# A change to a kernel

A Trainium2 kernel in raw Bass. Each change is traced through the code before it is run; then its result is given, and at the end why.

## The inputs

From the reference program:

~~~python
D_MODEL = 1024
BATCH = 1
SEQ = 256
DEPTH = 4
N_MIXERS = 3
N_SSD = (DEPTH + 2) // 3
N_SC = (DEPTH + 1) // 3
N_NA = DEPTH // 3
SSD_EXPAND = 2
SSD_D_INNER = SSD_EXPAND * D_MODEL
SSD_HEAD_DIM = 64
SSD_HEADS = SSD_D_INNER // SSD_HEAD_DIM
SSD_GROUPS = 8
SSD_STATE = 128
SSD_CONV = 5
SSD_CHUNK = 128
SSD_CONV_DIM = SSD_D_INNER + 2 * SSD_GROUPS * SSD_STATE
SSD_IN_DIM = SSD_D_INNER + SSD_CONV_DIM + 2 * SSD_HEADS
DT_MIN = 1e-3
DT_MAX = 1e-1
SC_CONV = 3
GRID_W = 64
NA_HEADS = 16
NA_HEAD_DIM = D_MODEL // NA_HEADS
NA_WIN_ROWS = 8
NA_WIN_COLS = 16
NA_QCOL_BLOCK = 16
NA_KEY_COLS = NA_QCOL_BLOCK + NA_WIN_COLS
FFN_DIM = 4 * D_MODEL
EPS = 1e-5
kernel_name = 'hybrid_ssd_shortconv_natten_encoder'
~~~

The reference program's inputs, by name, type and shape:

~~~text
x: float32 [1, 256, 1024]
ln_mix_g: float32 [4, 1024]
ln_mix_b: float32 [4, 1024]
ln_ffn_g: float32 [4, 1024]
ln_ffn_b: float32 [4, 1024]
ffn_w_in: float32 [4, 1024, 4096]
ffn_w_out: float32 [4, 4096, 1024]
ssd_w_in: float32 [2, 1024, 6208]
ssd_conv_w: float32 [2, 5, 4096]
ssd_conv_b: float32 [2, 4096]
ssd_dt_bias: float32 [2, 2, 32]
ssd_a_log: float32 [2, 2, 32]
ssd_d: float32 [2, 32]
ssd_norm_w: float32 [2, 2048]
ssd_w_out: float32 [2, 2048, 1024]
sc_w_in: float32 [1, 1024, 3072]
sc_conv_w: float32 [1, 3, 1024]
sc_w_out: float32 [1, 1024, 1024]
na_w_qkv: float32 [1, 1024, 3072]
na_rpb: float32 [1, 16, 15, 31]
na_w_out: float32 [1, 1024, 1024]
~~~

## The kernel

This version passes the check below. Parts that the changes do not touch are left out, as marked.

~~~python
from contextlib import ExitStack
import concourse.bass as bass
from concourse import mybir
F32 = mybir.dt.float32
F32R = mybir.dt.float32r
ALU = mybir.AluOpType
ACT = mybir.ActivationFunctionType
AX = mybir.AxisListType
P = 128
D = 1024
SEQ = 256
NT = SEQ // P
KT = D // P
DEPTH = 4
ALPHA = (2.0 * DEPTH) ** 0.25
EPS = 1e-5
FFN = 4 * D
DI = 2 * D
HD = 64
HEADS = DI // HD
G = 8
NST = 128
HPG = HEADS // G
TAPS = 5
CONV_DIM = DI + 2 * G * NST
CT = CONV_DIM // P
GW = DI // G
SC_TAPS = 3
GRID_W = 64
ROWS = SEQ // GRID_W
NAH = 16
NAD = D // NAH
WIN_R, WIN_C = 8, 16
RPB_R, RPB_C = 2 * WIN_R - 1, 2 * WIN_C - 1
BLOCK_HEADS = 4
QCOLS = GRID_W // 2
KCOLS = 40
KEYS = ROWS * KCOLS
WINDOW = (ROWS - 1) * RPB_C + KCOLS
WINDOW_PAD = 136
WINDOW_BUFS = 3
UNIT = 2048
COLS = UNIT // KT
RAW = 6
SPLIT = 5
ACTS = 4
HEAD_UNITS = 3
MLP_LAG = 4
SUMMED_APART = ("ssd",)
SPLIT_AT_NORMS = {"ffn": (1, 2, 3), "conv": (2, 3, 3), "attn": (3, 3, 3), "ssd": (1, 1, 1)}
HIGH_AT_TURNS = {"ffn": (2, 3), "conv": (3, 3), "attn": (3, 3)}
WIDE_FROM = 5
WIDE = FFN // COLS - WIDE_FROM
E_SIZE = 3072
E_SLOT = 2 * HPG * SEQ
TINY = 2.0e-38
GONE = -3.0e38
LAYERS = [("ssd", 0), ("conv", 0), ("attn", 0), ("ssd", 1)]
QKV_ORDER = ("vqk", "qkv")
def plan_units(layers):
    units, subs = [], []
    def add(names, kind, j, b):
        names[(kind, b)] = len(units)
        units.append((kind, j, b))
    for i, (kind, j) in enumerate(layers):
        names = {}
        if kind == "ssd":
            for g in range(G + 2):
                if g == 0 and j:
                    add(names, "dt", j, 0)
                if g < G - 1 and g != 1:
                    add(names, "z", j, g)
                if g == 0:
                    add(names, "z", j, 1)
                if g == 0 and not j:
                    add(names, "dt", j, 0)
                if g < G:
                    add(names, "bc", j, g)
                    add(names, "x", j, g)
                if g == G - 1:
                    add(names, "z", j, g)
                if g >= 2:
                    add(names, "so", j, g - 2)
        elif kind == "conv":
            for b in range(4):
                for what in ("cc", "ch", "cb"):
                    add(names, what, j, b)
                if b == 2:
                    add(names, "co", j, 0)
            for b in range(1, 4):
                add(names, "co", j, b)
        else:
            for b in range(4):
                for what in QKV_ORDER[b > 0]:
                    add(names, what, j, b)
            for b in range(4):
                add(names, "no", j, b)
        subs.append((kind, j, names))
        names = {}
        for b in range(FFN // COLS + MLP_LAG):
            if b < FFN // COLS:
                add(names, "fi", i, b)
            if b >= MLP_LAG:
                add(names, "fo", i, b - MLP_LAG)
        subs.append(("ffn", i, names))
    return units, subs
PAIRS = NAH // 2
def attention_order():
    halves = [(what, b, part) for b in range(1, 4) for what in QKV_ORDER[1] for part in range(2)]
    plan = [[halves.pop(0) for _ in range(3)] for _ in range(6)]
    return plan + [[("no", b, part) for part in range(2)] for b in range(2)]
ATT_DENSE = attention_order()
def silu_count(kind, m):
    order = ("bc", "x", "z") if m % G == G - 1 else ("z", "bc", "x")
    if m % G == 0 and kind != "z":
        return 3 * m + 2 + order.index(kind)
    if m % G == 1:
        return 3 * m + {"z": -1, "bc": 2, "x": 3}[kind]
    return 3 * m + 1 + order.index(kind)
def build(nc, x, ln_mix_g, ln_mix_b, ln_ffn_g, ln_ffn_b, ffn_w_in, ffn_w_out, ssd_w_in, ssd_conv_w,
          ssd_conv_b, ssd_dt_bias, ssd_a_log, ssd_d, ssd_norm_w, ssd_w_out, sc_w_in, sc_conv_w,
          sc_w_out, na_w_qkv, na_rpb, na_w_out, out):
    units, subs = plan_units(LAYERS)
    n_ssd = ssd_w_in.shape[0]
    def weight_parts(u):
        kind, j, b = units[u]
        def cols(w, c0, n):
            return w[j].rearrange("(k p) n -> p k n", p=P)[:, :, c0:c0 + n]
# ... lines 129 to 136 left out
        if kind in start:
# ... lines 138 to 141 left out
    with ExitStack() as ctx:
        def sb(name, shape, dt=F32):
            return ctx.enter_context(nc.sbuf_tensor(name, shape, dt))
        def sem(name):
            return ctx.enter_context(nc.semaphore(name))
# ... lines 147 to 154 left out
        E = sb("E", [P, 2, E_SIZE])
# ... lines 156 to 161 left out
        conv = sb("conv", [P, 2, 2, SEQ])
# ... lines 163 to 191 left out
        rows_dram = nc.dram_tensor("cumsum_dram", [n_ssd, 2 * HEADS, SEQ], F32, kind="Internal").ap()
        Y = [[ctx.enter_context(nc.psum_tensor(f"y{t}{n}", [P, 512], F32)) for n in range(2)] for t in range(NT)]
        A = [ctx.enter_context(nc.psum_tensor(f"acc{n}", [P, 512], F32)) for n in range(2)]
        I = [ctx.enter_context(nc.psum_tensor(f"inner{n}", [P, 512], F32)) for n in range(2)]
# ... lines 196 to 209 left out
        ln_out, xt_turned = sem("ln_out"), sem("xt_turned")
        xt_high, xt_low = sem("xt_high"), sem("xt_low")
        op_turned, op_high, op_low = sem("op_turned"), sem("op_high"), sem("op_low")
        relu_done, square_done = sem("relu_done"), sem("square_done")
        mlp_part, mlp_summed = sem("mlp_part"), sem("mlp_summed")
        dt_biased, dt_exp = sem("dt_biased"), sem("dt_exp")
        dt_copied, dt_turned = sem("dt_copied"), sem("dt_turned")
        a_steps, cs_acc, cs_copied, ncs_done = sem("a_steps"), sem("cs_acc"), sem("cs_copied"), sem("ncs_done")
        cs_turned, cs_rows = sem("cs_turned"), sem("cs_rows")
        pad_filled, first_tap, taps_done = sem("pad_filled"), sem("first_tap"), sem("taps_done")
        tanh_done, silu_done = sem("tanh_done"), sem("silu_done")
        xs_turned, xs_copied = sem("xs_turned"), sem("xs_copied")
        xs_scaled, xs_skip = sem("xs_scaled"), sem("xs_skip")
        dt_floor, dt_log, ends_done = sem("dt_floor"), sem("dt_log"), sem("ends_done")
        e_shifted, e_exp, e_joined, cb_ready, g_done = sem("e_shifted"), sem("e_exp"), sem("e_joined"), sem("cb_ready"), sem("g_done")
        cb_copied, own_done = sem("cb_copied"), sem("own_done")
        off_ready, off_scaled, off_added = sem("off_ready"), sem("off_scaled"), sem("off_added")
        yg_ready, y_added, gated = sem("yg_ready"), sem("y_added"), sem("gated")
        msq_done, rms_done, scaled = sem("msq_done"), sem("rms_done"), sem("scaled")
        sc_c, sc_prod, sc_gated = sem("sc_c"), sem("sc_prod"), sem("sc_gated")
        sc_tokens, sc_turned = sem("sc_tokens"), sem("sc_turned")
        qkv_done = sem("qkv_done")
        s_ready, s_biased, s_max, p_done = sem("s_ready"), sem("s_biased"), sem("s_max"), sem("p_done")
        pt_ready, pt_done, o_ready = sem("pt_ready"), sem("pt_done"), sem("o_ready")
        o_half_high, o_half_low = sem("o_half_high"), sem("o_half_low")
        bias_done, prob_zeroed, p_scale = sem("bias_done"), sem("prob_zeroed"), sem("p_scale")
        act_step, dve_step, pool_step = sem("act_step"), sem("dve_step"), sem("pool_step")
        def f(ap):
            return ap.bitcast(F32)
        def spread(ap, dims):
            return bass.AP(ap.tensor, ap.offset, [list(ap.ap[0])] + dims)
        def views(base):
            return base.rearrange("p (a b) -> p a b", a=2)
        flat = E[:, :, :].rearrange("p a b -> p (a b)")
        bias_all = flat[:, 0:NAH * 2 * KEYS].rearrange("p (h e) -> p h e", h=NAH)
        w0 = NAH * 2 * KEYS
        windows = flat[:, w0:w0 + WINDOW_BUFS * 2 * WINDOW_PAD].rearrange("p (n z e) -> p n z e", n=WINDOW_BUFS, z=2)
        w0 += WINDOW_BUFS * 2 * WINDOW_PAD
        win_mask = flat[:, w0:w0 + 2 * KCOLS].rearrange("p (z e) -> p z e", z=2)
        score_b = [th[:, n, 0:2 * KEYS] for n in range(2)]
        prob_b = [xsT[:, n, :, :].rearrange("p a b -> p (a b)") for n in range(2)]
        probT_b = [conv[:, n, :, :].rearrange("p a b -> p (a b)") for n in range(2)]
        col0 = (GRID_W - KCOLS, 0)
        xs_end, xs_own = tri_a[:, 2, :], tri_b[:, 2, :]
        def decay_slot(n):
            return flat[:, (n % 2) * E_SLOT:(n % 2 + 1) * E_SLOT]
        e0 = 2 * E_SLOT
        cross = [flat[:, e0 + n * SEQ:e0 + (n + 1) * SEQ] for n in range(2)]
        e0 += 2 * SEQ
        y_off = flat[:, e0:e0 + 512]
        e0 += 512
        diag_out = flat[:, e0:e0 + P]
        def gate_of(m):
            return flat[:, (m - 1) % 2 * E_SLOT:(m - 1) % 2 * E_SLOT + 512] if m % G == G - 1 else gate[:, :]
        n_par_dmas = (6, (n_ssd - 1) * 6 + 1)
        out_units = [u for u, (kind, _, _) in enumerate(units) if kind in ("so", "co", "no", "fo")]
        in_units = [u for u in range(len(units)) if u not in out_units]
        extra = [names[("fi", HEAD_UNITS - 1) if kind == "ffn" else ("z", 1)] for kind, _, names in subs if kind in ("ffn", "ssd")]
        wide = [u for u in in_units if units[u][0] == "fi" and units[u][2] >= WIDE_FROM]
        wide_of = {}
        acc_of = {u: A[k % 2] for k, u in enumerate(u for u in in_units if u not in extra and u not in wide)}
        acc_of.update({u: Y[0][0] for u in extra})
        inner_of = {}
        last_unit = [max(names.values()) for _, _, names in subs]
        block = ctx.enter_context(nc.Block())
        def load_parameters(engine, j, landed):
            engine.dma_start(ssd_rows[:, j, 0:TAPS, :],
                             ssd_conv_w[j].rearrange("a (c p) -> c a p", p=P)).then_inc(landed, 16)
            engine.dma_start(ssd_rows[:, j, TAPS, :],
                             ssd_conv_b[j].rearrange("(c p) -> c p", p=P)).then_inc(landed, 16)
            engine.dma_start(ssd_rows[0:DI // P, j, TAPS + 1, :],
                             ssd_norm_w[j].rearrange("(c p) -> c p", p=P)).then_inc(landed, 16)
            engine.dma_start(dt_bias[:, j, :], ssd_dt_bias[j:j + 1].rearrange("a b c -> a (b c)")
                             .to_broadcast([P, 2 * HEADS])).then_inc(landed, 16)
            engine.dma_start(a_neg[:, j, :], ssd_a_log[j:j + 1].rearrange("a b c -> a (b c)")
                             .to_broadcast([P, 2 * HEADS])).then_inc(landed, 16)
            engine.dma_start(skip[:, j, :], ssd_d[j:j + 1].to_broadcast([P, HEADS])).then_inc(landed, 16)
        @block.sync
        def _(sp):
            sp.dma_start(xs[:, 0, :], x[0, 0:P, :]).then_inc(x_landed[0], 16)
            for u in range(len(units)):
                if u == 1:
                    sp.dma_start(xs[:, 1, :], x[0, P:2 * P, :]).then_inc(x_landed[1], 16)
                    sp.wait_ge(x_landed[0], 16)
                if u == 3:
                    load_parameters(sp, 0, par_landed[0])
                parts, k, n = weight_parts(u)
                if u >= RAW:
                    sp.wait_ge(w_used, u - RAW + 1)
                dst = raw[:, u % RAW, 0:k * n].rearrange("p (k n) -> p k n", k=k)
                if len(parts) == 1:
                    src = parts[0][0]
                    sp.dma_start(dst[:, 0:k // 2, :], src[:, 0:k // 2, :]).then_inc(raw_landed[u % RAW], 16)
                    sp.dma_start(dst[:, k // 2:k, :], src[:, k // 2:k, :]).then_inc(raw_landed[u % RAW], 16)
                else:
                    for src, c0, c1 in parts:
                        sp.dma_start(dst[:, :, c0:c1], src).then_inc(raw_landed[u % RAW], 16)
            last = len(subs) - 1
            for t in range(NT):
                for c in range(2):
                    sp.wait_ge(ln_out, 4 * last + 2 * t + c + 1)
                    sp.dma_start(out[0, t * P:(t + 1) * P, c * 512:(c + 1) * 512],
                                 xs[:, t, c * 512:(c + 1) * 512]).then_inc(out_stored, 16)
            sp.wait_ge(out_stored, 2 * 16 * NT)
        @block.gpsimd
        def _(pool):
            step = [0]
            def own(ins):
                ins.then_inc(pool_step, 1)
                step[0] += 1
                pool.wait_ge(pool_step, step[0])
            own(nc.gpsimd.memset(ident[:, :], 0.0))
            own(nc.gpsimd.affine_select(out=ident[:, :], in_=ident[:, :], compare_op=ALU.not_equal, fill=1.0,
                                        base=0, pattern=[[-1, P]], channel_multiplier=1))
            nc.gpsimd.memset(half_neg[:, :], -0.5).then_inc(consts, 1)
# ... lines 325 to 345 left out
            def ln_power(s):
                for t in range(NT):
                    pool.wait_ge(var_done, 2 * s + t + 1)
                    nc.gpsimd.tensor_tensor(small[:, 2 + t:3 + t], small[:, t:t + 1], half_neg[:, 0:1],
                                            ALU.pow).then_inc(rstd_done, 1)
            for s, (kind, j, names) in enumerate(subs):
                load_gain_bias(s)
                if kind == "ssd":
                    first = group[0]
                    rows = rows_dram[j]
# ... lines 356 to 364 left out
                    def times_heads(dst, n, factors):
                        shape = [[GW, NT], [HD, HPG], [1, HD]]
                        return nc.gpsimd.tensor_tensor(spread(dst, shape), spread(tri_b[:, n % 2, :], shape),
                                                       factors, ALU.mult)
                    def scale_xs(g):
                        n = first + g
                        pool.wait_ge(xs_copied, n + 1)
                        if n:
                            pool.wait_ge(off_ready, n)
                        times_heads(xs_end, n, spread(to_end[:, 0, g * HPG:(g + 1) * HPG],
                                                      [[HEADS, NT], [1, HPG], [0, HD]])).then_inc(xs_scaled, 1)
                    def rms_power(g):
                        n = first + g
                        pool.wait_ge(msq_done, n + 1)
                        own(nc.gpsimd.tensor_scalar(small[:, 6:8], small[:, 4:6], 1.0 / GW, EPS, ALU.mult, ALU.add))
                        nc.gpsimd.tensor_tensor(small[:, 8:10], small[:, 6:8], half_neg[:, :], ALU.pow).then_inc(rms_done, 1)
# ... lines 381 to 395 left out
                    group[0] += G
                if s + 3 < len(subs) and subs[s + 3][0] == "attn":
                    zero = prob_b[0]
                    for n in range(2):
# ... lines 400 to 435 left out
        def _(pe):
# ... lines 437 to 439 left out
            def take(bank, freed_by):
                if bank in freed:
                    pe.wait_ge(*freed[bank])
                freed[bank] = freed_by
            def acc_bank(freed_by):
                k = acc_count[0] % 2
                acc_count[0] += 1
                take(("a", k), freed_by)
                return A[k]
            def inner_bank(key, freed_by, ring=(("i", 0), ("i", 1))):
                kind, k = ring[inn_count[0] % len(ring)]
                inn_count[0] += 1
                take((kind, k), freed_by)
                inner_of[key] = {"i": I, "a": A, "y": [Y[t][c] for t in range(NT) for c in range(2)]}[kind][k]
                return inner_of[key]
            def bank_at(where, key, freed_by):
                take(where, freed_by)
                kind, k = where
                inner_of[key] = {"i": I, "a": A, "y": [Y[t][c] for t in range(NT) for c in range(2)]}[kind][k]
                return inner_of[key]
            def weights(u):
                pe.wait_ge(w_high_done, u + 1)
                pe.wait_ge(w_low_done, u + 1)
                return w_high[:, u % SPLIT, :], w_low[:, u % RAW, :]
            def x_half(s, t, half):
                pe.wait_ge(xt_high, 4 * s + 2 * t + half + 1)
                pe.wait_ge(xt_low, 4 * s + 2 * t + half + 1)
# ... lines 467 to 527 left out
            def turn_dt():
                pe.wait_ge(dt_copied, 1)
                bank = inner_bank("dt", (dt_biased, 1))
                for t in range(NT):
                    mm = nc.tensor.transpose(bank[:, t * 2 * HEADS:(t + 1) * 2 * HEADS], csT[:, t * P:(t + 1) * P],
                                             ident[0:2 * HEADS, 0:2 * HEADS])
                mm.then_inc(dt_turned, 1)
            def used(mm):
                mm.then_inc(w_used, 1)
            FORM = {"bc": features, "x": features, "z": tokens, "dt": tokens, "fi": features, "cb": features,
# ... lines 538 to 583 left out
            def out_half(s, u, part, first):
                mm = out_part(s, u, n["opu"], first, False, [part])
                if part:
                    mm.then_inc(w_used, 1)
                    n["opu"] += 1
# ... lines 589 to 600 left out
            def early_turn(s):
                return 0 < s < len(subs) and subs[s - 1][0] in ("ffn", "conv")
            def head_units(s, us):
                banks = {}
                inside = subs[s][0] != "attn"
                for t in range(NT):
                    if not (inside if t else early_turn(s)):
# ... lines 608 to 662 left out
            def turn_ssd_parameters(j):
                pe.wait_ge(par_landed[j], 16 * n_par_dmas[j])
                bank = inner_bank(("par", j), (par_done, 2 * (j + 1)))
                for q in range(TAPS + 2):
                    rows = CT if q <= TAPS else DI // P
                    mm = nc.tensor.transpose(bank[:, q * CT:q * CT + rows], ssd_rows[0:rows, j, q, :], ident[0:rows, 0:rows])
                mm.then_inc(par_turned, 1)
            def turn_conv_parameters():
                pe.wait_ge(consts, 2)
                bank = inner_bank(("par", n_ssd), (par_done, 2 * n_ssd + 1))
                for q in range(SC_TAPS):
                    mm = nc.tensor.transpose(bank[:, q * KT:(q + 1) * KT], sc_rows[:, q, :], ident[0:KT, 0:KT])
                mm.then_inc(par_turned, 1)
            for s, (kind, j, names) in enumerate(subs):
                if kind == "ffn":
                    last = FFN // COLS - 1
                    head_units(s, [names[("fi", b)] for b in range(HEAD_UNITS)])
# ... lines 680 to 698 left out
                elif kind == "ssd":
# ... lines 700 to 716 left out
                    def cumsum():
# ... lines 718 to 720 left out
                        H = HEADS
# ... lines 722 to 726 left out
                    def cumsum_rows():
                        pe.wait_ge(cs_copied, n0 // G + 1)
                        bank = inner_bank(("cs_rows", j), (cs_rows, n0 // G + 1))
                        for t in range(NT):
                            mm = nc.tensor.transpose(bank[0:2 * HEADS, t * P:(t + 1) * P], cs[:, t, :], ident[:, :])
                        mm.then_inc(cs_turned, 1)
# ... lines 733 to 864 left out
                else:
# ... lines 866 to 904 left out
                    def dense(plan):
                        for what, blk, part in plan:
                            if what == "no":
                                out_half(s, names[(what, blk)], part, blk == 0)
                            else:
                                project_half(names[(what, blk)], part, banks)
# ... lines 911 to 924 left out
                    out_half(s, names[("no", 2)], 1, False)
                    tail(s, [names[("no", 3)]])
                if kind != "ssd":
                    n["op"] += FFN // COLS if kind == "ffn" else 4
        def in_token_order(bank):
            ap = bank[:, :]
            return bass.AP(ap.tensor, ap.offset + SEQ - 1, [list(ap.ap[0]), [-QCOLS, ROWS], [-P, 2], [-1, QCOLS]])
        def by_grid(operand):
            return operand.rearrange("p (r z c) -> p r z c", r=ROWS, z=2)
        def tap(j, q, ct):
            return ssd_par[:, j, q, ct:ct + 1]
        def channel_tiles(kind, g):
            return (2 * g, 2 * g + 1) if kind == "x" else (2 * G + g, 3 * G + g)
        @block.scalar
        def _(act):
            n = dict.fromkeys(["split", "step", "op", "turned", "grp", "conv", "th", "mlp", "norm"], 0)
            def split_to(last):
                while n["split"] <= min(last, len(units) - 1):
                    u = n["split"]
                    n["split"] += 1
                    _, k, c = weight_parts(u)
                    act.wait_ge(raw_landed[u % RAW], 32 * (u // RAW + 1))
                    if u >= SPLIT:
                        act.wait_ge(w_used, u - SPLIT + 1)
                    c0 = 0
                    if u == 0:
                        c0 = k * c // 2
                        nc.scalar.activation(w_high[:, 0, 0:c0], raw[:, 0, 0:c0], ACT.Copy).then_inc(first_high, 1)
                    nc.scalar.activation(w_high[:, u % SPLIT, c0:k * c], raw[:, u % RAW, c0:k * c],
                                         ACT.Copy).then_inc(w_high_done, 1)
            def finished(u):
                act.wait_ge(w_used, u + 1)
                return acc_of.get(u)
            def result(u):
                split_to(u + 4)
                return finished(u)
            def operand(o):
                if o >= ACTS:
                    act.wait_ge(w_used, out_units[o - ACTS] + 1)
                return opT[:, o % ACTS, 0, :, :]
            def sum_squares(s, t):
                n["norm"] += 1
                act.wait_ge(mean_known, n["norm"])
                for c in range(2):
                    ins = nc.scalar.activation((sq, gate)[c][:, :], xs[:, t, c * 512:(c + 1) * 512], ACT.Square, scale=D ** -0.5,
                                               bias=moments[:, 2:3], accum_out=moments[:, 4 + c:5 + c])
                ins.then_inc(squares_summed, 1)
            def operand_high(o, ready, count):
                act.wait_ge(ready, count)
                nc.scalar.activation(operand(o), conv[:, o % 2, :, :], ACT.Copy).then_inc(op_high, 1)
            for s, (kind, j, names) in enumerate(subs):
                for t in range(NT):
                    if s and subs[s - 1][0] in SUMMED_APART:
                        split_to(last_unit[s - 1] + 2 + t)
                        sum_squares(s - 1, t)
                        split_to(last_unit[s - 1] + 3)
                    elif s:
                        split_to(last_unit[s - 1] + HIGH_AT_TURNS[subs[s - 1][0]][t])
                    for half in range(2):
                        act.wait_ge(xt_turned, 4 * s + 2 * t + half + 1)
                        bank = inner_of[("xt", s, t, half)]
                        nc.scalar.activation(xT[:, 4 * half:4 * half + 4, 0, t * P:(t + 1) * P],
                                             bank[:, :].rearrange("p (k c) -> p k c", k=4), ACT.Copy).then_inc(xt_high, 1)
                    if not s:
                        split_to(t)
                if kind == "ffn":
                    blocks = FFN // COLS
                    for b in range(blocks + 1):
                        if b < blocks:
                            o = n["op"] + b
                            if b < WIDE_FROM:
                                bank = result(names[("fi", b)])
                                if o >= 2:
                                    act.wait_ge(op_low, o - 1)
                                nc.scalar.activation(conv[:, o % 2, :, :], views(bank[:, :]), ACT.Relu).then_inc(relu_done, 1)
                            else:
                                result(names[("fi", b)])
                                act.wait_ge(op_low, o - 1)
                                for c in range(2):
                                    ins = nc.scalar.activation(conv[:, o % 2, c, :], wide_of[names[("fi", b)]][c][:, SEQ:2 * SEQ], ACT.Copy)
                                ins.then_inc(mlp_part, 1)
                        if b >= 1:
                            split_to(names[("fi", b + 1)] + 3 if b + 1 < blocks else names[("fi", blocks - 1)] + 5)
                            m = n["mlp"]
                            n["mlp"] += 1
                            o = n["op"] + b - 1
                            if b > HEAD_UNITS:
                                operand_high(o, square_done, m + 1)
                            else:
                                n["turned"] += 1
                                act.wait_ge(op_turned, n["turned"])
                                nc.scalar.activation(operand(o), views(inner_of[("op", o)][:, :]), ACT.Copy).then_inc(op_high, 1)
                    n["op"] += blocks
                elif kind == "ssd":
                    n0 = n["grp"]
                    n["grp"] += G
                    mixer = n0 // G
                    def start_conv(kind, g):
                        c = n["conv"]
                        n["conv"] += 1
                        bank = finished(names[(kind, g)])
                        if c >= 2:
                            act.wait_ge(taps_done, 2 * (c - 1))
                        nc.scalar.activation(pad[:, c % 2, :, 2:2 + SEQ], views(bank[:, :]), ACT.Copy).then_inc(pad_filled, 1)
                        act.wait_ge(pad_filled, c + 1)
                        if c >= 2:
                            act.wait_ge(silu_done, silu_count("x" if c % 2 else "bc", (c - 2) // 2))
                        for q, ct in enumerate(channel_tiles(kind, g)):
                            nc.scalar.activation(conv[:, c % 2, q, :], pad[:, c % 2, q, 0:SEQ], ACT.Identity,
                                                 bias=tap(j, TAPS, ct), scale=tap(j, 0, ct)).then_inc(first_tap, 1)
                    def tanh_of(src, scale):
                        m = n["th"]
                        n["th"] += 1
                        if m >= 2:
                            act.wait_ge(silu_done, m - 1)
                        nc.scalar.activation(th[:, m % 2, :], src, ACT.Tanh, scale=scale).then_inc(tanh_done, 1)
                    def conv_tanh(back=0):
                        c = n["conv"] - 1 - back
                        act.wait_ge(taps_done, 2 * (c + 1))
                        tanh_of(conv[:, c % 2, :, :].rearrange("p a b -> p (a b)"), 1.0)
# ... lines 1045 to 1053 left out
                    def shift_decays(g):
                        shift_heads(g, range(HPG)).then_inc(e_shifted, 1)
# ... lines 1056 to 1064 left out
                    def copy_cross(g):
                        m = n0 + g
                        act.wait_ge(cb_ready, m + 1)
                        if m >= 2:
                            act.wait_ge(off_ready, m - 1)
                        nc.scalar.activation(cross[m % 2], inner_of[("cb", m)][:, P:P + SEQ], ACT.Copy).then_inc(cb_copied, 1)
                    def copy_xs(g):
                        m = n0 + g
                        act.wait_ge(xs_turned, m + 1)
                        if m >= 2:
                            act.wait_ge(yg_ready, m - 1)
                            act.wait_ge(xs_skip, m - 1)
                        nc.scalar.activation(tri_b[:, m % 2, :], inner_of[("xs", m)][:, :], ACT.Copy).then_inc(xs_copied, 1)
                    def squares(g):
                        m = n0 + g
                        act.wait_ge(gated, m + 1)
                        if m:
                            act.wait_ge(rms_done, m)
                        for t in range(NT):
                            ins = nc.scalar.activation(sq[:, t * GW:(t + 1) * GW], gate_of(m)[:, t * GW:(t + 1) * GW],
                                                       ACT.Square, accum_out=small[:, 4 + t:5 + t])
                        ins.then_inc(msq_done, 1)
                    def normalise(g):
                        act.wait_ge(rms_done, n0 + g + 1)
                        for t in range(NT):
                            v = gate_of(n0 + g)[:, t * GW:(t + 1) * GW]
                            ins = nc.scalar.activation(v, v, ACT.Copy, scale=small[:, 8 + t:9 + t])
                        ins.then_inc(scaled, 1)
                    def gated_high(g):
                        o = n["op"] + g
                        n["turned"] += 1
                        act.wait_ge(op_turned, n["turned"])
                        dst = operand(o)
                        for c in range(2):
                            ins = nc.scalar.activation(dst[:, c, :], inner_of[("op", o)][:, c * SEQ:(c + 1) * SEQ],
                                                       ACT.Copy, scale=tap(j, TAPS + 1, 2 * g + c))
                        ins.then_inc(op_high, 1)
                    def z_tanh(g):
                        bank = finished(names[("z", g)])
                        tanh_of(bank[:, :], 0.5)
# ... lines 1105 to 1119 left out
                    nc.scalar.activation(dtt[:, 1, :, :], dtt[:, 0, :, :], ACT.Abs).then_inc(act_step, 1)
                    n["step"] += 1
                    act.wait_ge(act_step, n["step"])
                    nc.scalar.activation(dtt[:, 2, :, :], dtt[:, 1, :, :], ACT.Exp, scale=-1.0).then_inc(dt_exp, 1)
                    split_to(first + 4)
                    act.wait_ge(dt_floor, mixer + 1)
                    nc.scalar.activation(dtt[:, 6, :, :], dtt[:, 7, :, :], ACT.Ln).then_inc(dt_log, 1)
                    split_to(first + 5)
                    if s:
                        z_tanh(0)
                    z_tanh(1)
                    act.wait_ge(ncs_done, mixer + 1)
                    nc.scalar.activation(to_end[:, :, :], to_end[:, :, :], ACT.Exp)
                    nc.scalar.activation(from_end[:, :, :].rearrange("p t c -> p (t c)"),
                                         cs[:, :, :].rearrange("p t c -> p (t c)")[:, HEADS:3 * HEADS],
                                         ACT.Exp).then_inc(ends_done, 1)
                    start_conv("bc", 0)
                    act.wait_ge(cs_rows, mixer + 1)
                    act.dma_start(rows_dram[j], csT[:, :]).then_inc(rows_stored, 16)
                    split_to(first + 7)
                    conv_tanh()
                    start_conv("x", 0)
                    split_to(first + 8)
                    conv_tanh()
                    start_conv("bc", 1)
                    copy_cross(0)
                    copy_xs(0)
                    shift_decays(0)
                    conv_tanh()
                    start_conv("x", 1)
                    decays(0, early)
                    decays(0, late)
                    shift_decays(1)
                    split_to(first + 9)
                    conv_tanh()
                    for i in range(2, G - 1):
                        z_tanh(i)
                        copy_cross(i - 1)
                        copy_xs(i - 1)
                        if i == 2:
                            decays(1, early)
                            decays(1, late)
                            squares(0)
                            split_to(first + 10)
                            normalise(0)
                        else:
                            if i == 3:
                                decays(2, early)
                                decays(2, late)
                            split_to(names[("z", i)] + 4)
                            shift_decays(i)
                        start_conv("bc", i)
                        if i == 2:
                            gated_high(0)
                            split_to(first + 11)
                            shift_decays(2)
                            squares(1)
                            split_to(names[("bc", 2)] + 4)
                            normalise(1)
                            start_conv("x", 2)
                            conv_tanh(1)
                            gated_high(1)
                            split_to(names[("x", 2)] + 4)
                            conv_tanh()
                        else:
                            split_to(names[("bc", i)] + 4)
                            conv_tanh()
                            squares(i - 1)
                            decays(i, early)
                            normalise(i - 1)
                            start_conv("x", i)
                            decays(i, late)
                            split_to(names[("x", i)] + 4)
                            conv_tanh()
                            gated_high(i - 1)
                        if i > 2:
                            split_to(names[("so", i - 2)] + 4)
                    copy_cross(G - 2)
                    copy_xs(G - 2)
                    start_conv("bc", G - 1)
                    shift_decays(G - 1)
                    start_conv("x", G - 1)
                    conv_tanh(1)
                    split_to(names[("bc", G - 1)] + 4)
                    decays(G - 1, early)
                    decays(G - 1, late)
                    conv_tanh()
                    copy_cross(G - 1)
                    copy_xs(G - 1)
                    squares(G - 2)
                    z_tanh(G - 1)
                    normalise(G - 2)
                    split_to(names[("x", G - 1)] + 4)
                    squares(G - 1)
                    gated_high(G - 2)
                    normalise(G - 1)
                    gated_high(G - 1)
                    split_to(names[("z", G - 1)] + 4)
                    n["op"] += G
                elif kind == "conv":
                    for b in range(5):
                        if b < 4:
                            bank = result(names[("cc", b)])
                            if b >= 2:
                                act.wait_ge(sc_prod, b - 1)
                            nc.scalar.activation(th[:, b % 2, :], bank[:, :], ACT.Copy).then_inc(sc_c, 1)
                        if b >= 1:
                            split_to(names[("cb", b - 1)] + 4)
                            operand_high(n["op"], sc_gated, b)
                            n["op"] += 1
                else:
                    def keep_qkv(what, b):
                        bank = result(names[(what, b)])
                        if b == 3:
                            act.wait_ge(o_ready, 2)
                        dst = {"q": tri_a, "k": tri_b, "v": tri_c}[what][:, b % 3, :]
                        if what == "q":
# ... lines 1237 to 1258 left out
                    def keep_probs(p):
                        for h in (2 * p, 2 * p + 1):
                            act.wait_ge(pt_ready, h + 1)
                            if p:
                                act.wait_ge(o_ready, p)
                            nc.scalar.activation(probT_b[h % 2], inner_of[("pt", h)][:, :], ACT.Copy).then_inc(pt_done, 1)
                    def out_high(p):
                        c = p % 2
                        act.wait_ge(o_ready, p + 1)
                        nc.scalar.activation(by_grid(operand(n["op"])[:, c, :]), in_token_order(inner_of[("o", p)]),
                                             ACT.Copy).then_inc(op_high if c else o_half_high, 1)
                        n["op"] += c
# ... lines 1271 to 1276 left out
                        for what, b in complete[:-1]:
                            keep_qkv(what, b)
                        if len(complete) == 1:
                            split_to(names[complete[0]] + 4)
                        if p >= 1:
                            keep_probs(p - 1)
                        for what, b in complete[-1:]:
                            keep_qkv(what, b)
                        if p >= 6:
                            split_to(names[("no", 3)] + p - 5)
                        if p >= 1:
                            out_high(p - 1)
                    keep_probs(PAIRS - 1)
                    out_high(PAIRS - 1)
            split_to(len(units) - 1)
        @block.vector
        def _(dve):
            n = dict.fromkeys(["split", "step", "op", "turned", "grp", "conv", "th", "mlp", "norm"], 0)
            V = nc.vector
            def step(ins):
                ins.then_inc(dve_step, 1)
                n["step"] += 1
                return n["step"]
            def after(count):
                dve.wait_ge(dve_step, count)
            def chain(ins):
                after(step(ins))
            def split_to(last):
                while n["split"] <= min(last, len(units) - 1):
                    u = n["split"]
                    n["split"] += 1
                    _, k, c = weight_parts(u)
                    dve.wait_ge(raw_landed[u % RAW], 32 * (u // RAW + 1))
                    c0 = 0
                    if u == 0:
                        c0 = k * c // 2
                        dve.wait_ge(first_high, 1)
                        V.tensor_tensor(w_low[:, 0, 0:c0], raw[:, 0, 0:c0], f(w_high[:, 0, 0:c0]),
                                        ALU.subtract).then_inc(first_low, 1)
                    dve.wait_ge(w_high_done, u + 1)
                    V.tensor_tensor(w_low[:, u % RAW, c0:k * c], raw[:, u % RAW, c0:k * c],
                                    f(w_high[:, u % SPLIT, c0:k * c]), ALU.subtract).then_inc(w_low_done, 1)
            def finished(u):
                dve.wait_ge(w_used, u + 1)
                return acc_of.get(u)
            def result(u):
                split_to(u + 4)
                return finished(u)
            def operand(o):
                if o >= ACTS:
                    dve.wait_ge(w_used, out_units[o - ACTS] + 1)
                return opT[:, o % ACTS, 1, :, :], f(opT[:, o % ACTS, 0, :, :])
            def operand_low(o, src):
                dve.wait_ge(op_high, o + 1)
                low, high = operand(o)
                V.tensor_tensor(low, src, high, ALU.subtract).then_inc(op_low, 1)
            def norm(s, t):
                split_to(last_unit[s] + SPLIT_AT_NORMS[subs[s][0]][2 * t])
                dve.wait_ge(y_ready, 3 * s + 1 + 2 * t)
                halves = [xs[:, t, c * 512:(c + 1) * 512] for c in range(2)]
                a = step(V.scalar_tensor_tensor(out=halves[0], in0=halves[0], scalar=ALPHA, in1=Y[t][0][:, :],
                                                op0=ALU.mult, op1=ALU.add))
                after(a)
                V.bn_stats(stats[:, 0, :], halves[0])
                if t == 0:
                    dve.wait_ge(y_ready, 3 * s + 2)
                else:
                    dve.wait_ge(w_used, last_unit[s] + 1)
                V.scalar_tensor_tensor(out=halves[1], in0=halves[1], scalar=ALPHA, in1=Y[t][1][:, :],
                                       op0=ALU.mult, op1=ALU.add).then_inc(y_free, 1)
                dve.wait_ge(y_free, 2 * s + t + 1)
                chain(V.bn_stats(stats[:, 1, :], halves[1]))
                chain(V.bn_aggr(mv[:, :], stats[:, :, :]))
                V.tensor_scalar(small[:, t:t + 1], mv[:, 1:2], EPS, None, ALU.add).then_inc(var_done, 1)
                dve.wait_ge(gb_landed, 32 * (s + 1))
                cents = []
                for c in range(2):
                    cents.append(step(V.scalar_tensor_tensor(out=halves[c], in0=halves[c], scalar=mv[:, 0:1],
                                                             in1=gb[:, 0, c * 512:(c + 1) * 512],
                                                             op0=ALU.subtract, op1=ALU.mult)))
                dve.wait_ge(rstd_done, 2 * s + t + 1)
                for c in range(2):
                    after(cents[c])
                    V.scalar_tensor_tensor(out=halves[c], in0=halves[c], scalar=small[:, 2 + t:3 + t],
                                           in1=gb[:, 1, c * 512:(c + 1) * 512],
                                           op0=ALU.mult, op1=ALU.add).then_inc(ln_out, 1)
            def norm_summed_apart(s, t):
                split_to(last_unit[s] + 1)
                dve.wait_ge(y_ready, 3 * s + 1 + 2 * t)
                halves = [xs[:, t, c * 512:(c + 1) * 512] for c in range(2)]
                step(V.scalar_tensor_tensor(out=halves[0], in0=halves[0], scalar=ALPHA, in1=Y[t][0][:, :],
                                            op0=ALU.mult, op1=ALU.add, accum_out=moments[:, 0:1]))
                if t == 0:
                    dve.wait_ge(y_ready, 3 * s + 2)
                else:
                    dve.wait_ge(w_used, last_unit[s] + 1)
                V.scalar_tensor_tensor(out=halves[1], in0=halves[1], scalar=ALPHA, in1=Y[t][1][:, :],
                                       op0=ALU.mult, op1=ALU.add, accum_out=moments[:, 1:2]).then_inc(y_free, 1)
                after(n["step"])
                dve.wait_ge(y_free, 2 * s + t + 1)
                V.tensor_scalar(moments[:, 2:3], moments[:, 0:1], moments[:, 1:2], -D ** -1.5, ALU.add,
                                ALU.mult).then_inc(mean_known, 1)
                chain(V.tensor_scalar(moments[:, 3:4], moments[:, 0:1], moments[:, 1:2], -1.0 / D, ALU.add, ALU.mult))
                dve.wait_ge(gb_landed, 32 * (s + 1))
                for c in range(2):
                    cent = step(V.scalar_tensor_tensor(out=th[:, c, :], in0=halves[c], scalar=moments[:, 3:4],
                                                       in1=gb[:, 0, c * 512:(c + 1) * 512],
                                                       op0=ALU.add, op1=ALU.mult))
                n["norm"] += 1
                dve.wait_ge(squares_summed, n["norm"])
                V.tensor_scalar(small[:, t:t + 1], moments[:, 4:5], moments[:, 5:6], EPS, ALU.add,
                                ALU.add).then_inc(var_done, 1)
                split_to(last_unit[s] + 2 + t)
                after(cent)
                dve.wait_ge(rstd_done, 2 * s + t + 1)
                for c in range(2):
                    V.scalar_tensor_tensor(out=halves[c], in0=th[:, c, :], scalar=small[:, 2 + t:3 + t],
                                           in1=gb[:, 1, c * 512:(c + 1) * 512],
                                           op0=ALU.mult, op1=ALU.add).then_inc(ln_out, 1)
            for s, (kind, j, names) in enumerate(subs):
                for t in range(NT):
                    if s:
                        if subs[s - 1][0] in SUMMED_APART:
                            norm_summed_apart(s - 1, t)
                        else:
                            norm(s - 1, t)
                        split_to(last_unit[s - 1] + SPLIT_AT_NORMS[subs[s - 1][0]][1 + t])
                    for half in range(2):
                        m = 4 * s + 2 * t + half + 1
                        dve.wait_ge(xt_high, m)
                        dst = xT[:, 4 * half:4 * half + 4, :, t * P:(t + 1) * P]
                        V.tensor_tensor(dst[:, :, 1, :], inner_of[("xt", s, t, half)][:, :].rearrange("p (k c) -> p k c", k=4),
                                        f(dst[:, :, 0, :]), ALU.subtract).then_inc(xt_low, 1)
                    if not s:
                        split_to(t)
                if kind == "ffn":
                    def turned_low(o):
                        dve.wait_ge(op_turned, n["turned"] + 1)
                        n["turned"] += 1
                        operand_low(o, views(inner_of[("op", o)][:, :]))
                    for b in range(FFN // COLS):
                        o = n["op"]
                        n["op"] += 1
                        m = n["mlp"]
                        n["mlp"] += 1
                        u = names[("fi", b)]
                        result(u)
                        if b < WIDE_FROM:
                            dve.wait_ge(relu_done, WIDE_FROM * (s // 2) + b + 1)
                            V.tensor_tensor(conv[:, o % 2, :, :], conv[:, o % 2, :, :], conv[:, o % 2, :, :],
                                            ALU.mult).then_inc(square_done, 1)
                        else:
                            dve.wait_ge(mlp_part, WIDE * (s // 2) + b - WIDE_FROM + 1)
                            for c in range(2):
                                y = conv[:, o % 2, c, :]
                                ins = V.tensor_tensor(y, y, wide_of[u][c][:, 0:SEQ], ALU.add)
                            ins.then_inc(mlp_summed, 1)
                            dve.wait_ge(mlp_summed, WIDE * (s // 2) + b - WIDE_FROM + 1)
                            V.scalar_tensor_tensor(out=conv[:, o % 2, :, :], in0=conv[:, o % 2, :, :], scalar=0.0,
                                                   in1=conv[:, o % 2, :, :], op0=ALU.max, op1=ALU.mult).then_inc(square_done, 1)
                        if b + 1 < FFN // COLS:
                            split_to(names[("fi", b + 1)] + 3)
                        else:
                            split_to(u + 5)
                        if 1 <= b <= HEAD_UNITS:
                            turned_low(o - 1)
                        if b >= HEAD_UNITS:
                            dve.wait_ge(square_done, m + 1)
                            operand_low(o, conv[:, o % 2, :, :])
                elif kind == "ssd":
                    n0 = n["grp"]
                    n["grp"] += G
                    mixer = n0 // G
                    def time_constants():
                        if s:
                            bank = finished(names[("dt", 0)])
                        else:
                            dve.wait_ge(dt_turned, 1)
                            bank = inner_of["dt"]
                        cols = 2 * HEADS
                        V.tensor_tensor(dtt[:, 0, :, :], bank[:, 0:NT * cols].rearrange("p (t c) -> p t c", t=NT),
                                        spread(dt_bias[:, j, :], [[0, NT], [1, cols]]), ALU.add).then_inc(dt_biased, 1)
                        dve.wait_ge(dt_exp, mixer + 1)
                        v, w1, e, r, r2, a = (dtt[:, q, :, :] for q in range(6))
# ... lines 1461 to 1491 left out
                    def silu(dst, half_y):
                        m = n["th"]
                        n["th"] += 1
                        dve.wait_ge(tanh_done, m + 1)
                        V.scalar_tensor_tensor(out=dst, in0=th[:, m % 2, :], scalar=1.0, in1=half_y,
                                               op0=ALU.add, op1=ALU.mult).then_inc(silu_done, 1)
# ... lines 1498 to 1506 left out
                    def join_decays(g):
                        m = n0 + g
                        dve.wait_ge(e_shifted, m + 1)
                        e = decay_slot(m).rearrange("p (d b l) -> p d b l", d=2, l=P)
                        V.copy_predicated(e[:, 0, :, :], spread(suffix[:, :].bitcast(mybir.dt.uint32), [[0, 2 * HPG], [1, P]]),
                                          e[:, 1, :, :]).then_inc(e_joined, 1)
# ... lines 1513 to 1552 left out
                    def add_cross(g):
                        scale_cross(g)
                        add_own(g)
                    def rms_known(g):
                        dve.wait_ge(rms_done, n0 + g + 1)
# ... lines 1558 to 1568 left out
                    def silu_z(g):
                        m = n0 + g
                        bank = finished(names[("z", g)])
                        if m >= 3:
                            dve.wait_ge(gated, m - 2)
                        silu(tri_c[:, m % 3, :], bank[:, :])
                    def silu_bc(g, y):
                        m = n0 + g
                        if m >= 2:
                            dve.wait_ge(cb_ready, m - 1)
                        silu(tri_a[:, m % 2, :], y)
                    def silu_x(g, y):
                        m = n0 + g
                        if m >= 2:
                            dve.wait_ge(xs_turned, m - 1)
                        silu(xsT[:, m % 2, :, :].rearrange("p a b -> p (a b)"), y)
# ... lines 1585 to 1768 left out
            for t in range(NT):
                norm(len(subs) - 1, t)
_INS = ["x", "ln_mix_g", "ln_mix_b", "ln_ffn_g", "ln_ffn_b", "ffn_w_in", "ffn_w_out", "ssd_w_in", "ssd_conv_w",
        "ssd_conv_b", "ssd_dt_bias", "ssd_a_log", "ssd_d", "ssd_norm_w", "ssd_w_out", "sc_w_in", "sc_conv_w",
        "sc_w_out", "na_w_qkv", "na_rpb", "na_w_out"]
def kernel(**inputs):
# ... lines 1775 to 1779 left out
    for name in _INS:
        a = np.ascontiguousarray(inputs[name])
        arrays[f"in_{name}"] = a
        args.append(nc.dram_tensor(f"in_{name}", a.shape, mybir.dt.from_np(a.dtype), kind="ExternalInput").ap())
    args.append(nc.dram_tensor("out_x", (1, SEQ, D), F32, kind="ExternalOutput").ap())
# ... lines 1785 to 1788 left out
~~~

## The check

Each version is built for the chip and then run in the instruction-level simulator with its race detector on. The run must end, and the outputs must be finite and agree with the reference within bounds. A version can fail by a data race, a semaphore race, a deadlock, NaN or inf, wrong values, a read of memory that it has not written, or a refusal by the build. The simulator fills memory that was never written with NaN and refuses most reads of bytes that still belong to an earlier tile.

## Change 1, to the kernel above

~~~diff
--- before.py
+++ after.py
@@ -47,8 +47,8 @@
 HEAD_UNITS = 3
 MLP_LAG = 4
 SUMMED_APART = ("ssd",)
-SPLIT_AT_NORMS = {"ffn": (1, 2, 3), "conv": (2, 3, 3), "attn": (3, 3, 3), "ssd": (1, 1, 1)}
-HIGH_AT_TURNS = {"ffn": (2, 3), "conv": (3, 3), "attn": (3, 3)}
+SPLIT_AT_NORMS = {"ffn": (1, 2, 2), "ffn_ssd": (1, 2, 3), "conv": (2, 3, 3), "attn": (3, 3, 3), "ssd": (1, 1, 1)}
+HIGH_AT_TURNS = {"ffn": (2, 2), "ffn_ssd": (2, 3), "conv": (3, 3), "attn": (3, 3)}
 WIDE_FROM = 5
 WIDE = FFN // COLS - WIDE_FROM
 E_SIZE = 3072
@@ -264,6 +264,9 @@
         n_par_dmas = (6, (n_ssd - 1) * 6 + 1)
         out_units = [u for u, (kind, _, _) in enumerate(units) if kind in ("so", "co", "no", "fo")]
         in_units = [u for u in range(len(units)) if u not in out_units]
+        def boundary(s):
+            kinds = [kind for kind, _, _ in subs[s:s + 2]]
+            return "ffn_ssd" if kinds == ["ffn", "ssd"] else kinds[0]
         extra = [names[("fi", HEAD_UNITS - 1) if kind == "ffn" else ("z", 1)] for kind, _, names in subs if kind in ("ffn", "ssd")]
         wide = [u for u in in_units if units[u][0] == "fi" and units[u][2] >= WIDE_FROM]
         wide_of = {}
@@ -979,7 +982,7 @@
                         sum_squares(s - 1, t)
                         split_to(last_unit[s - 1] + 3)
                     elif s:
-                        split_to(last_unit[s - 1] + HIGH_AT_TURNS[subs[s - 1][0]][t])
+                        split_to(last_unit[s - 1] + HIGH_AT_TURNS[boundary(s - 1)][t])
                     for half in range(2):
                         act.wait_ge(xt_turned, 4 * s + 2 * t + half + 1)
                         bank = inner_of[("xt", s, t, half)]
@@ -1174,9 +1177,9 @@
                             split_to(first + 11)
                             shift_decays(2)
                             squares(1)
+                            start_conv("x", 2)
+                            normalise(1)
                             split_to(names[("bc", 2)] + 4)
-                            normalise(1)
-                            start_conv("x", 2)
                             conv_tanh(1)
                             gated_high(1)
                             split_to(names[("x", 2)] + 4)
@@ -1331,7 +1334,7 @@
                 low, high = operand(o)
                 V.tensor_tensor(low, src, high, ALU.subtract).then_inc(op_low, 1)
             def norm(s, t):
-                split_to(last_unit[s] + SPLIT_AT_NORMS[subs[s][0]][2 * t])
+                split_to(last_unit[s] + SPLIT_AT_NORMS[boundary(s)][2 * t])
                 dve.wait_ge(y_ready, 3 * s + 1 + 2 * t)
                 halves = [xs[:, t, c * 512:(c + 1) * 512] for c in range(2)]
                 a = step(V.scalar_tensor_tensor(out=halves[0], in0=halves[0], scalar=ALPHA, in1=Y[t][0][:, :],
@@ -1400,7 +1403,7 @@
                             norm_summed_apart(s - 1, t)
                         else:
                             norm(s - 1, t)
-                        split_to(last_unit[s - 1] + SPLIT_AT_NORMS[subs[s - 1][0]][1 + t])
+                        split_to(last_unit[s - 1] + SPLIT_AT_NORMS[boundary(s - 1)][1 + t])
                     for half in range(2):
                         m = 4 * s + 2 * t + half + 1
                         dve.wait_ge(xt_high, m)
~~~

### Trace

1. Hunks in order.
 - Constants: `"ffn"` becomes `(1, 2, 2)` in `SPLIT_AT_NORMS` and `(2, 2)` in `HIGH_AT_TURNS`. A new key `"ffn_ssd"` holds the old numbers.
 - `boundary(s)`: a new helper over `subs[s:s + 2]`.
 - ScalarE turns: the `HIGH_AT_TURNS` index goes through `boundary(s - 1)`. It touches `w_high`, `w_high_done` and `raw`.
 - ScalarE ssd, i == 2: `start_conv("x", 2)` moves ahead of `normalise(1)`, and both now precede `split_to(names[("bc", 2)] + 4)`. It touches `pad`, `conv`, `gate`, `w_high` and their semaphores.
 - VectorE `norm` and the split after it: the index goes through `boundary`. It touches `w_low` and `w_low_done`.

2. Are all keys defined? `subs` is ssd(0), ffn(1), conv(2), ffn(3), attn(4), ffn(5), ssd(6), ffn(7).
 - boundary(0) has kinds ["ssd", "ffn"], giving "ssd". boundary(1) and boundary(3) give "ffn". boundary(2) gives "conv", 4 gives "attn", 5 gives "ffn_ssd" and 6 gives "ssd".
 - boundary(7) slices one element, so `kinds == ["ffn"]` and the result is "ffn".
 - `HIGH_AT_TURNS` has no "ssd", but that branch is taken by `SUMMED_APART` first.
 - The helper is defined in `build` before `nc.Block()`, so both engine bodies see it.
 No lookup fails.

3. What changes at 1→2 and 3→4? Let L = `last_unit[s - 1]`.
 - ScalarE: the t=0 split stays at L+2. The t=1 split was L+3 and is now L+2, which does nothing.
 - VectorE: norm t=0 stays at L+1 and the split after it at L+2. Norm t=1 was L+3 and is now L+2. The split after it is also L+2.
 Unit L+3 is therefore split later on both engines: `cb` block 0 for conv, `k` block 0 for attention.

4. Could PE need L+3 before it turns token tile 1? ScalarE at t=1 waits `xt_turned` ≥ 4s+3 and 4s+4. If PE multiplied unit L+3 with tile 0 before turning tile 1, it would wait `w_high_done` ≥ L+4 while ScalarE waits for the turn, which is a cycle.
 - The body of `head_units` is partly left out, so its unit count has to come from printed lines.
 - `extra` gives the bank `Y[0][0]` only to `("fi", HEAD_UNITS - 1)` and `("z", 1)`, the third unit of an ffn and of an ssd. With two banks `A[0]` and `A[1]`, those subs can hold three accumulations open over both token tiles.
 - Conv and attention have no such extra bank. Their L+1, L+2 and L+3 go to `A[k % 2]`, so L+3 shares a bank with L+1. L+3 cannot be open while L+1 still waits for tile 1.
 - So L+3 starts after both tiles of L+1 are finished, which is after the tile-1 turn.
 The cycle does not exist for conv or attn. For ssd, where z1 is L+3 (dt L+1, z0 L+2, z1 L+3) with a bank of its own, the cycle could exist, and `"ffn_ssd": (2, 3)` and `(1, 2, 3)` keep the old numbers.

5. Is L+3 then split before anything waits on its result?
 - ScalarE in conv, b=0: `result(names[("cc", 0)])` runs `split_to(u + 4)` = L+5 ahead of `finished(u)`. Split L+3 waits `w_used` ≥ L-1. Split L+5 waits `w_used` ≥ L+1, the last unit of the old sub, which PE retires without L+3.
 - Attention: `keep_qkv` begins with `result(names[(what, b)])`, v0 = L+1, again splitting to L+5 first.
 - VectorE in conv and attention is left out. Its first split of L+3 must precede its first wait on a product that needs L+3. The old code already left L+4 and L+5 to that body. In conv, `sc_c` comes from cc0 alone, and ch0 is L+2, so even a wait ahead of a split there would be met. In attention the first split of L+3 is not visible, so a small risk stays.

6. Slot reuse under later splits. `w_high` slot u%5 is rewritten after `act.wait_ge(w_used, u - SPLIT + 1)`. PE's `weights(u)` had waited `w_low_done`, so VectorE's read of that slot is over too. `raw` and `w_low` slot u%6 are refilled or rewritten only after `sp.wait_ge(w_used, u - RAW + 1)` and `raw_landed`. Delaying a split weakens none of these waits.

7. Final norm, s=7: `last_unit[7]` is `len(units) - 1`, and `min(last, len(units) - 1)` makes every split beyond it empty. It is unaffected.

8. Unit numbers in an ssd, f the first index: g=0 takes f to f+4 (bc0 f+3, x0 f+4), then bc1 f+5, x1 f+6, z2 f+7, bc2 f+8, x2 f+9, so0 f+10, z3 f+11, bc3 f+12. `split_to(names[("bc", 2)] + 4)` is f+12. The assignment of `first` is left out. Taken as f, `split_to(first + 11)` has already issued the high parts of x2 and so0 before the moved call.

9. Waits of `start_conv("x", 2)`. The order bc0, x0, bc1, x1, bc2, x2 gives c=5.
 - `taps_done` ≥ 8: the taps of x1 (c=3).
 - `silu_done` ≥ silu_count("x", 1) = 3+3 = 6: z0, z1, bc0, x0, bc1, x1, so the sixth is x1. In the second mixer c=21 and silu_count("x", 9) = 27+3 = 30, which is 24+6.
 - Both are already implied by `squares(1)`, just before it, which waits `gated` ≥ 2. Group 1 cannot be gated without the silu of x1.
 - The call writes `pad[:, 1]` and `conv[:, 1]`, whose readers these waits cover. `normalise(1)` touches `gate`, since 1 % 8 is not 7, and `small`. The footprints are disjoint.

10. Does PE reach x2 without `normalise(1)` or split f+12? `finished` waits `w_used` ≥ f+10.
 - The weights of x2 are split high. VectorE produces low parts in order, so a stop at `w_high_done` for f+12 comes after low f+9.
 - The bank: counting units outside `extra` and `wide`, z0 0, dt 1, bc0 2, x0 3, bc1 4, x1 5, z2 6, bc2 7, x2 8, so x2 reuses the bank of z2. It needs z2's consumer, the seventh silu, whose tanh ScalarE issued at the head of this iteration.
 - Could PE turn group 1's gated block before x2? That would wait `scaled` ≥ 2 from `normalise(1)`, now behind x2, and would deadlock. The PE ssd order is left out. ScalarE consumes that turn in `gated_high(1)`, after x2 and `conv_tanh(1)`, and its operand serves so1 = f+14. Both place the turn after x2, though neither line proves it.

11. Does a consumer of f+12 suffer? bc3 is wanted only at i=3, and both calls now ahead of the split end on events that precede it. `normalise(1)` waits `rms_done` ≥ 2 from `rms_power(1)`, which needs only `msq_done` from `squares(1)`. GpSimd takes `msq_done` in its own order, and the shift of `start_conv` does not feed it.

12. Same-engine hazards: `start_conv` waits `pad_filled` ≥ c+1 before the first taps read `pad`. `normalise` waits `rms_done`, which follows `msq_done` on the last `squares` instruction. The counts of `pad_filled`, `first_tap`, `scaled` and `w_high_done` each come from one engine in unchanged order, so no wait gains a second way to be met.

13. Weighing. No arithmetic changes and no guard is removed; only progress is at stake. The riskiest move is `start_conv("x", 2)` waiting for PE ahead of `normalise(1)`; its buffers are closed by `taps_done`, `silu_done` and the earlier `split_to(first + 11)`, its progress by the late place of `gated_high(1)`. The delayed L+3 is closed by the bank assignment in `extra` and by `result`'s split before its wait. The forecast is a pass; a deadlock in the unprinted PE or VectorE order is the remaining risk.

Verdict before the run: it passes the check (chance of passing: 86 in 100).

### Result

The version passed the check. It also gave the right result on a Trainium2 chip.

## Why change 1 passed

A near version deadlocked:

~~~text
DeadlockException: Deadlock detected!
simulate(): machine quiescent with 9 timeline(s) still parked — deadlock:
  Core 0: PE waits for ACT, ACT waits for PE.
  Core 0: PE is stuck at I-8439 (EventSemaphore, just before kernel.py:494): w_high_done (Sem118) is 163 and must be >= 164. ACT I-12925 (Activation, kernel.py:953) would add 1, but comes 3 instructions after I-12920, where ACT is stuck; 62 more instructions would add to it.
  Core 0: ACT is stuck at I-12920 (Activation, kernel.py:986): xt_turned (Sem134) is 26 and must be >= 27. PE I-8457 (Matmult, kernel.py:599) would add 1, but comes 17 instructions after I-8439, where PE is stuck; 5 more instructions would add to it.
[cut]
~~~

From that version to this one:

~~~diff
--- before.py
+++ after.py
@@ -48,6 +48,6 @@
 MLP_LAG = 4
 SUMMED_APART = ("ssd",)
-SPLIT_AT_NORMS = {"ffn": (1, 2, 2), "conv": (2, 3, 3), "attn": (3, 3, 3), "ssd": (1, 1, 1)}
-HIGH_AT_TURNS = {"ffn": (2, 2), "conv": (3, 3), "attn": (3, 3)}
+SPLIT_AT_NORMS = {"ffn": (1, 2, 2), "ffn_ssd": (1, 2, 3), "conv": (2, 3, 3), "attn": (3, 3, 3), "ssd": (1, 1, 1)}
+HIGH_AT_TURNS = {"ffn": (2, 2), "ffn_ssd": (2, 3), "conv": (3, 3), "attn": (3, 3)}
 WIDE_FROM = 5
 WIDE = FFN // COLS - WIDE_FROM
@@ -265,4 +265,7 @@
         out_units = [u for u, (kind, _, _) in enumerate(units) if kind in ("so", "co", "no", "fo")]
         in_units = [u for u in range(len(units)) if u not in out_units]
+        def boundary(s):
+            kinds = [kind for kind, _, _ in subs[s:s + 2]]
+            return "ffn_ssd" if kinds == ["ffn", "ssd"] else kinds[0]
         extra = [names[("fi", HEAD_UNITS - 1) if kind == "ffn" else ("z", 1)] for kind, _, names in subs if kind in ("ffn", "ssd")]
         wide = [u for u in in_units if units[u][0] == "fi" and units[u][2] >= WIDE_FROM]
@@ -980,5 +983,5 @@
                         split_to(last_unit[s - 1] + 3)
                     elif s:
-                        split_to(last_unit[s - 1] + HIGH_AT_TURNS[subs[s - 1][0]][t])
+                        split_to(last_unit[s - 1] + HIGH_AT_TURNS[boundary(s - 1)][t])
                     for half in range(2):
                         act.wait_ge(xt_turned, 4 * s + 2 * t + half + 1)
@@ -1332,5 +1335,5 @@
                 V.tensor_tensor(low, src, high, ALU.subtract).then_inc(op_low, 1)
             def norm(s, t):
-                split_to(last_unit[s] + SPLIT_AT_NORMS[subs[s][0]][2 * t])
+                split_to(last_unit[s] + SPLIT_AT_NORMS[boundary(s)][2 * t])
                 dve.wait_ge(y_ready, 3 * s + 1 + 2 * t)
                 halves = [xs[:, t, c * 512:(c + 1) * 512] for c in range(2)]
@@ -1401,5 +1404,5 @@
                         else:
                             norm(s - 1, t)
-                        split_to(last_unit[s - 1] + SPLIT_AT_NORMS[subs[s - 1][0]][1 + t])
+                        split_to(last_unit[s - 1] + SPLIT_AT_NORMS[boundary(s - 1)][1 + t])
                     for half in range(2):
                         m = 4 * s + 2 * t + half + 1
~~~

The easiest place to break is the turn before the second ssd (s = 6), the only ffn that an ssd follows.

Units up to that point number 33+32+16+32+16+32 = 161, so the last ffn unit is L = 160. The ssd then begins with `dt` 161, `z0` 162 and `z1` 163. `z1` has a bank of its own, `Y[0][0]`, so PE can start it on token tile 0 before tile 1 is turned.

The near version used `"ffn": (2, 2)` there too. ACT split only to L+2 = 162 and then waited for `xt_turned` ≥ 4·6+2+1 = 27, with the count at 26. PE waited for `w_high_done` ≥ 164, which is the high half of unit 163. The Activation that adds it comes after ACT's wait, and the Matmult that adds the turn comes after PE's wait. That is a cycle.

`boundary` returns "ffn_ssd" for this pair, and `HIGH_AT_TURNS` gives `(2, 3)`, so ACT splits 163 before waiting. The `(1, 2, 3)` row makes VectorE write the low half before its `xt_high` wait; a VectorE cycle without it is likely, but not run.

After 1→2 and 3→4, L+3 shares an `A` bank with L+1, so it cannot be open before the tile-1 turn. The rule comes from the code: a split that PE needs before a turn must precede the wait for that turn.

The trace in hindsight. The forecast was right. Step 4 decided it: it named the cycle that the near version then showed, at `w_high_done` ≥ L+4 = 164, and the `"ffn_ssd"` numbers that prevent it.

One side statement in step 4 is false: `("z", 1)` as "the third unit of an ffn and of an ssd". In the first ssd the order is z0, z1, dt, so z1 is the second; it is third only in the second ssd, the one that matters.

Steps 4, 5, 8 and 10 rested partly on left-out lines: `head_units`, the VectorE bodies, the value of `first`, and the PE ssd order. The pass settles, for the simulator, the doubts about the delayed L+3 in attention and about `start_conv("x", 2)` ahead of `normalise(1)`. The chip run gave the right result.

To carry over. When weight splits are moved later around a wait for a turn, check for each following layer kind whether a unit with a bank of its own lets the PE need that split before it issues the turn, and check each engine that produces a half of the weights.
